# A change to a kernel

A Trainium2 kernel in Tile for eight cores. Each change is traced through the code before it is run; then its result is given, and at the end why.

## The inputs

From the reference program:

~~~python
D_MODEL = 2048
BATCH = 1
SEQ = 512
DEPTH = 2
D_FOURIER = D_MODEL // 4
FOURIER_GROUP = 128
N_FOURIER_GROUPS = D_FOURIER // FOURIER_GROUP
D_DIFF = D_MODEL // 2
DIFF_HEAD_DIM = 128
DIFF_HALF_DIM = DIFF_HEAD_DIM // 2
N_DIFF_HEADS = D_DIFF // DIFF_HEAD_DIM
D_GMLP = D_MODEL - D_FOURIER - D_DIFF
GMLP_GROUP = 128
N_GMLP_GROUPS = D_GMLP // GMLP_GROUP
CHUNK = 128
SPLIT_SIZES = (D_FOURIER, D_FOURIER, D_DIFF, D_DIFF, D_DIFF, D_DIFF, D_GMLP, D_GMLP, D_GMLP)
D_IN = sum(SPLIT_SIZES)
N_BUCKETS = 32
MAX_DISTANCE = 128
Q_BLOCK = 128
EPS = 1e-6
kernel_name = "hybrid_fourier_diffattn_sgu_encoder"
_drawn_inputs = setup_float32
def setup_float32(seed: int = 0) -> dict:
    key = jax.random.key(0)
    ks = jax.random.split(key, 13)
    nrm = jax.random.normal
    x = nrm(ks[0], (BATCH, SEQ, D_MODEL), jnp.float32)
    w_in = nrm(ks[1], (DEPTH, D_MODEL, D_IN), jnp.float32) * D_MODEL ** -0.5
    pre_gain = 1.0 + 0.02 * nrm(ks[2], (DEPTH, D_MODEL), jnp.float32)
    post_gain = 1.0 + 0.02 * nrm(ks[3], (DEPTH, D_MODEL), jnp.float32)
    w_fourier = nrm(ks[4], (DEPTH, D_FOURIER, D_FOURIER), jnp.float32) * D_FOURIER ** -0.5
    lambda_qk = 0.1 * nrm(ks[5], (DEPTH, 4, DIFF_HALF_DIM), jnp.float32)
    diff_out_gain = 1.0 + 0.02 * nrm(ks[6], (DEPTH, D_DIFF), jnp.float32)
    sg_v_gain = 1.0 + 0.02 * nrm(ks[7], (DEPTH, D_GMLP), jnp.float32)
    w_spatial = nrm(ks[8], (DEPTH, N_GMLP_GROUPS, CHUNK, CHUNK), jnp.float32) * CHUNK ** -0.5
    b_spatial = 1.0 + 0.02 * nrm(ks[9], (DEPTH, N_GMLP_GROUPS, CHUNK), jnp.float32)
    w_out = nrm(ks[10], (DEPTH, D_MODEL, D_MODEL), jnp.float32) * D_MODEL ** -0.5
    rel_bias = 0.5 * nrm(ks[11], (N_BUCKETS, N_DIFF_HEADS), jnp.float32)
    return {"x": x, "w_in": w_in, "pre_gain": pre_gain, "post_gain": post_gain,
            "w_fourier": w_fourier, "lambda_qk": lambda_qk, "diff_out_gain": diff_out_gain,
            "sg_v_gain": sg_v_gain, "w_spatial": w_spatial, "b_spatial": b_spatial,
            "w_out": w_out, "rel_bias": rel_bias}
def setup_float32(seed=0):
    import zlib
    import numpy as np
    out = dict(_drawn_inputs(seed))
    spreads = {}
    factors = {}
    for name, (base, spread) in spreads.items():
        noise = np.random.default_rng([zlib.crc32(name.encode()), seed]).standard_normal(out[name].shape)
        drawn = base * np.exp(spread * noise) if base else spread * noise
        out[name] = __import__('jax').numpy.asarray(drawn.astype(out[name].dtype))
    for name, factor in factors.items():
        out[name] = (out[name] * factor).astype(out[name].dtype)
    return out
def setup_inputs():
    return {k: jnp.asarray(v).astype(jnp.bfloat16) for k, v in setup_float32(0).items()}
~~~

## The kernel

This version passes the check below. Lines that stand in the diff are not repeated here, as marked.

~~~python
import math
import numpy as np
import ml_dtypes
import concourse.bass as bass
from concourse import mybir
BF = mybir.dt.bfloat16
F32 = mybir.dt.float32
ACT = mybir.ActivationFunctionType
ALU = mybir.AluOpType
AX = mybir.AxisListType
GROUPS = [list(range(8))]
EPS = 1e-6
def input_shard_spec():
    return {}
def _consts():
    bf = ml_dtypes.bfloat16
    n = np.arange(128)
    ang = 2 * np.pi * ((n[:, None] * n[None, :]) % 128) / 128
    cg, sg = np.cos(ang), np.sin(ang)
    cs = [np.concatenate([cg[:, h * 64:h * 64 + 64], -sg[:, h * 64:h * 64 + 64]], 1) for h in range(2)]
    rel = np.arange(1024) - 511
    a = np.abs(rel)
    large = 8 + np.array([int(np.floor(8 * math.log2(max(v, 1) / 8) / 4 + 1e-9)) if v >= 8 else 0 for v in a])
    bucket = np.where(rel > 0, 16, 0) + np.where(a < 8, a, np.minimum(large, 15))
    onehot = np.zeros((128, 1024))
    onehot[bucket[:1023], np.arange(1023)] = 1.0
    kc = np.concatenate([np.eye(128), cs[0], cs[1]], 1).astype(bf)
    oh = onehot[:32].astype(bf)
    s = np.arange(512)
    sang = 2 * np.pi * ((s[:, None] * s[None, :]) % 512) / 512
    c, sn = np.cos(sang).reshape(4, 128, 512), np.sin(sang).reshape(4, 128, 512)
    dft = np.stack([c, sn]).transpose(2, 0, 1, 3).reshape(128, 4096).astype(bf)
    return kc, oh, dft
def kernel(tc, ins, outs):
    nc = tc.nc
    kc_np, oh_np, dft_np = _consts()
    kc_d = nc.inline_tensor(kc_np, name="kconst")
    oh_d = nc.inline_tensor(oh_np, name="ohconst")
    dft_d = nc.inline_tensor(dft_np, name="dftconst")
    pid = nc.sync.partition_id()
    gpid = nc.gpsimd.partition_id()
    x = ins["x"]
    w_in, w_out = ins["w_in"], ins["w_out"]
    with (
        tc.sbuf_pool(name="const", bufs=1) as cp,
        tc.sbuf_pool(name="work", bufs=2) as wp,
        tc.psum_pool(name="ps", bufs=1) as pp,
        tc.tile_pool(name="dram", bufs=1, space=bass.MemoryType.DRAM) as dp,
# ... lines 49 to 56 stand in the diff
        xt = ct([128, 4, 2048], BF, "xt", tag="big")
        xv = x[0].rearrange("(t p) d -> p t d", p=128)
        W, Wo = [], []
        for l in range(2):
            share = {"vu1": "wq0", "g21": "wtk0", "bg1": "wk0"}
            W.append({n: ct([128, 16, 256 if n == "tk" else 128], BF, f"w{n}{l}", tag=share.get(f"{n}{l}"))
                      for n in ("k", "tk", "q", "vu", "g2", "bg")})
            Wo.append(ct([128, 2, 8, 256], BF, f"wo{l}"))
# ... lines 65 to 74 stand in the diff
            for n in names:
                if n in ("q", "k", "bg"):
                    load_cols(w[n], l, pid * 128 + {"q": 1024, "k": 2048, "bg": 4096}[n], 128)
                elif n == "tk":
                    load_cols(w[n][:, :, 128:192], l, pid * 64, 64)
                    load_cols(w[n][:, :, 0:128], l, pid * 128 + 3072, 128)
                    load_cols(w[n][:, :, 192:256], l, pid * 64 + 5632, 64)
                elif n == "vu":
                    load_cols(w[n][:, :, 0:64], l, oth * 64 + 5632, 64)
                    load_cols(w[n][:, :, 64:128], l, pid * 64 + 5120, 64)
                else:
                    load_cols(w[n][:, :, 0:64], l, pid * 64 + 512, 64)
                    load_cols(w[n][:, :, 64:128], l, pid * 64 + 6144, 64)
        def load_wo(l):
            o = w_out[l]
            col = bass.ds(pid * 256, 256)
# ... lines 91 to 130 stand in the diff
        ones_bf = ct([128, 128], BF, "ones_bf")
        nc.vector.memset(ones_bf[:], 1.0)
        ones_f = ct([128, 128], F32, "ones_f")
        nc.vector.memset(ones_f[:], 1.0)
        epst = ct([128, 1], F32, "epst")
# ... lines 136 to 143 stand in the diff
        pvp = pmm((128, 22), BF)
        nc.tensor.transpose(pvp[:], stg[:], ident[0:22, 0:22])
        pv = ct([128, 22], F32, "pv")
        nc.vector.tensor_copy(pv[:], pvp[:])
        def rsq(out, in_, scale):
            nc.scalar.activation(out, in_, ACT.Ln, scale=scale, bias=epst[0:in_.shape[0], :])
            nc.scalar.activation(out, out, ACT.Exp, scale=-0.5)
        rtok = [ct([128, 4], F32, f"rtok{l}") for l in range(2)]
        rbc = [ct([128, 512], F32, f"rbc{l}") for l in range(2)]
        xT = [ct([128, 16, 256], BF, f"xT{s}") for s in range(2)]
        hg = [ct([128, 8, 2, 256], BF, f"hg{s}", tag=f"xT{s}") for s in range(2)]
# ... lines 155 to 169 stand in the diff
            rp = pmm((128, 256))
            for u in range(2):
                dgx = wp.tile([128, 128], F32, name="dgx")
# ... lines 173 to 183 stand in the diff
            kT[l] = ct([128, 512], BF, f"kT{l}", tag="kT")
            v[l] = ct([128, 4, 128], BF, f"v{l}", tag="v")
            a[l] = ct([128, 4, 64], BF, f"a{l}", tag="a")
            vs[l] = ct([128, 4, 64], BF, f"vs{l}", tag="vs")
            vg[l] = ct([128, 4, 64], BF, f"vg{l}", tag="vg")
            vu[l] = ct([128, 512], BF, f"vu{l}", tag="vu")
            gt[l] = ct([128, 2, 2, 256], BF, f"gt{l}", tag="gt")
            sown[l] = ct([128, 4], F32, f"sown{l}", tag="sown")
            uvg[l] = ct([128, 8, 512], BF, f"uvg{l}", tag="big")
            yg[l] = [[ct([128, 8, 256], BF, f"yg{l}{s}{h}", tag=f"yg{s}{h}") for h in range(2)] for s in range(2)]
        def feat(n, l, s):
            ps = pmm((128, 256))
            for k in range(16):
                nc.tensor.matmul(ps[:], W[l][n][:, k, :], hT(l, k, s), start=(k == 0), stop=(k == 15))
            return ps
        def sl(s):
            return slice(s * 256, (s + 1) * 256)
        def p_k(l, s):
            ps = feat("k", l, s)
            nc.vector.tensor_tensor(kT[l][:, sl(s)], ps[:], rbc[l][:, sl(s)], op=ALU.mult)
        def p_q(l, s):
            ps = feat("q", l, s)
            nc.vector.scalar_tensor_tensor(qT[l][:, sl(s)], ps[:], 0.125, rbc[l][:, sl(s)], op0=ALU.mult, op1=ALU.mult)
        def p_tok(l, s):
            for t in (2 * s, 2 * s + 1):
                ps = pmm((128, 256))
                o = (t % 2) * 128
                for k in range(16):
                    nc.tensor.matmul(ps[:], hT(l, k, s)[:, o:o + 128], W[l]["tk"][:, k, :], start=(k == 0), stop=(k == 15))
                rt = rtok[l][:, t:t + 1]
                nc.scalar.activation(v[l][:, t, :], ps[:, 0:128], ACT.Copy, scale=rt)
                nc.vector.tensor_scalar(a[l][:, t, :], ps[:, 128:192], rt, None, op0=ALU.mult)
                nc.vector.tensor_scalar(vs[l][:, t, :], ps[:, 192:256], rt, None, op0=ALU.mult)
        def dft_seq(l):
            ps = pmm()
            for h in range(2):
# ... lines 220 to 285 stand in the diff
            for u in range(2):
                ts = slice(u * 128, (u + 1) * 128)
                nc.tensor.matmul(ps[64:128, ts], vg[l][:, 2 * s + u, :], wsT[l][:], start=True, stop=False)
# ... lines 289 to 296 stand in the diff
            nc.tensor.matmul(so[:], ones_bf[:], sqb[:], start=True, stop=True)
            og = wp.tile([128, 256], F32, name="og")
            nc.vector.scalar_tensor_tensor(og[:], o[:], gl[:, l:l + 1], gt[l][:, s, 1, :], op0=ALU.mult, op1=ALU.mult)
            ro = wp.tile([128, 256], F32, name="ro")
# ... lines 301 to 344 stand in the diff
                nc.tensor.matmul(ps[:, u:u + 1], st[:, u * 128:(u + 1) * 128], ones_bf[0:8, 0:1], start=True, stop=True)
            rsq(rtok[1][:, 2 * s:2 * s + 2], ps[:], 1.0 / 2048)
        def resid_tok(s):
            for j in range(2):
                ps = pmm((128, 256))
                for u in range(2):
                    t = 2 * s + u
# ... lines 352 to 391 stand in the diff
        for h in range(2):
            ps = pmm()
            nc.tensor.matmul(ps[:], relbb[:], oh[:, h * 512:(h + 1) * 512], start=True, stop=True)
            nc.vector.tensor_copy(drow[:, h * 512:(h + 1) * 512], ps[:])
        dscr = dp.tile([128, 1024], BF, name="dscr")
        gq.dma_start(out=dscr[:], in_=drow[:])
# ... lines 398 to 403 stand in the diff
        nc.vector.reduce_sum(lsum[:], lprod[:], axis=AX.X)
        lexp = ct([128, 2, 2], F32, "lexp")
        nc.scalar.activation(lexp[:], lsum[:], ACT.Exp)
        neglam = ct([128, 2], F32, "neglam")
        nc.vector.tensor_tensor(neglam[:], lexp[:, :, 1], lexp[:, :, 0], op=ALU.subtract)
        gl = ct([128, 2], F32, "gl")
        for l in range(2):
            li = 0.8 - 0.6 * math.exp(-0.3 * l)
            nc.vector.tensor_scalar(neglam[:, l:l + 1], neglam[:, l:l + 1], -li, None, op0=ALU.add)
            nc.vector.tensor_scalar(gl[:, l:l + 1], pv[:, 20 + l:21 + l], 1.0 - li, None, op0=ALU.mult)
        pgg = ct([128, 2], F32, "pgg")
        nc.vector.tensor_tensor(pgg[:], pv[:, 16:18], pv[:, 18:20], op=ALU.mult)
        wsT, pq = [], []
        for l in range(2):
            ps = pmm((128, 128), BF)
            nc.tensor.transpose(ps[:], ws[:, l, :], ident)
            t_ = ct([128, 128], BF, f"wsT{l}")
            nc.vector.tensor_copy(t_[:], ps[:])
            wsT.append(t_)
            pqt = ct([128, 8, 64], BF, f"pq{l}")
            ps = pmm((128, 8, 64))
            for r in range(8):
                nc.tensor.matmul(ps[:, r, :], kc[:, 128 + 128 * (r % 2):256 + 128 * (r % 2)], wf[:, l, r // 2, :], start=True, stop=True)
# ... lines 427 to 438 stand in the diff
        for j in range(2):
            ps = pmm((128, 512), BF)
            for t in range(4):
# ... lines 442 to 473 stand in the diff
~~~

## The check

Each version is built for the chip and then run in the instruction-level simulator with its race detector on. The run must end, and the outputs must be finite and agree with the reference within bounds. A version can fail by a data race, a semaphore race, a deadlock, NaN or inf, wrong values, a read of memory that it has not written, or a refusal by the build. The simulator fills memory that was never written with NaN and refuses most reads of bytes that still belong to an earlier tile. Tile gives a tile its slot at its first write; tiles of one tag take their slots in the order in which the code first writes them, while other ready work may be reordered; a deadlock over slots is found when the kernel is built.

## Change 1, to the kernel above

~~~diff
--- before.py
+++ after.py
@@ -49,8 +49,8 @@
     ):
         def ct(shape, dt, name, tag=None, bufs=1):
             return cp.tile(shape, dt, name=name, tag=tag or name, bufs=bufs)
-        def pmm(shape=(128, 512), dt=F32):
-            return pp.tile(list(shape), dt, name="pmm", tag="mm", bufs=2)
+        def pmm(shape=(128, 512), dt=F32, tag="mm"):
+            return pp.tile(list(shape), dt, name="p" + tag, tag=tag, bufs={"mm": 3, "lg": 2}[tag])
         kc = ct([128, 384], BF, "kc")
         nc.sync.dma_start(out=kc[:], in_=kc_d[:, :])
         ident = kc[:, 0:128]
@@ -65,10 +65,15 @@
         dft = ct([128, 2, 4, 512], BF, "dft")
         def load_x(t):
             nc.sync.dma_start(out=xt[:, t, :], in_=xv[:, t, :])
+        paced = []
         def load_cols(dst, l, col, n):
             v = w_in[l].rearrange("(t p) c -> p t c", p=128)
             for h in range(2):
-                nc.sync.dma_start(out=dst[:, h * 8:h * 8 + 8, :], in_=v[:, h * 8:h * 8 + 8, bass.ds(col, n)])
+                d = nc.sync.dma_start(out=dst[:, h * 8:h * 8 + 8, :], in_=v[:, h * 8:h * 8 + 8, bass.ds(col, n)])
+                if l == 1:
+                    if len(paced) >= 2:
+                        tc.add_manual_dep(d.ins, paced[-2].ins.name, mybir.DependencyInfo(mybir.DependencyClass.Sync, mybir.DependencyReason.DATA), reason="pace")
+                    paced.append(d)
         oth = pid + 1 - 2 * (pid % 2)
         def load_w(l, names):
             w = W[l]
@@ -91,40 +96,38 @@
             nc.sync.dma_start(out=Wo[l][0:64, 0, :, :], in_=o[0:512, :].rearrange("(r p) c -> p r c", p=64)[:, :, col])
             nc.sync.dma_start(out=Wo[l][64:128, 0, :, :], in_=o[1536:2048, :].rearrange("(r p) c -> p r c", p=64)[:, :, col])
             nc.sync.dma_start(out=Wo[l][:, 1, :, :], in_=o[512:1536, :].rearrange("(r p) c -> p r c", p=128)[:, :, col])
+        stg = ct([22, 128], BF, "stg")
+        nc.sync.dma_start(out=stg[0:16, :], in_=ins["pre_gain"][0].rearrange("(k p) -> k p", p=128))
         load_x(0)
+        nc.sync.dma_start(out=stg[16:18, :], in_=ins["pre_gain"][1].rearrange("(k p) -> k p", p=128)[bass.ds(pid * 2, 2), :])
+        nc.sync.dma_start(out=stg[18:20, :], in_=ins["post_gain"][0].rearrange("(k p) -> k p", p=128)[bass.ds(pid * 2, 2), :])
+        nc.sync.dma_start(out=stg[20:22, :], in_=ins["diff_out_gain"][:, bass.ds(pid * 128, 128)])
         load_x(1)
         load_w(0, ["k"])
         load_x(2)
         load_x(3)
-        load_w(0, ["tk", "q"])
+        load_w(0, ["tk"])
         nc.sync.dma_start(out=dft[:], in_=dft_d[:, :].rearrange("p (a t s) -> p a t s", a=2, t=4))
-        load_w(0, ["vu", "g2", "bg"])
+        load_w(0, ["q", "vu", "g2", "bg"])
         load_wo(0)
-        load_w(1, ["k", "tk", "q", "vu", "g2", "bg"])
-        load_wo(1)
-        stg = ct([22, 128], BF, "stg")
+        relb = ct([32, 1], BF, "relb")
         gq = nc.gpsimd
-        gq.dma_start(out=stg[0:16, :], in_=ins["pre_gain"][0].rearrange("(k p) -> k p", p=128))
-        gq.dma_start(out=stg[16:18, :], in_=ins["pre_gain"][1].rearrange("(k p) -> k p", p=128)[bass.ds(gpid * 2, 2), :])
-        gq.dma_start(out=stg[18:20, :], in_=ins["post_gain"][0].rearrange("(k p) -> k p", p=128)[bass.ds(gpid * 2, 2), :])
-        gq.dma_start(out=stg[20:22, :], in_=ins["diff_out_gain"][:, bass.ds(gpid * 128, 128)])
-        relb = ct([32, 1], BF, "relb")
         gq.dma_start(out=relb[:], in_=ins["rel_bias"][:, bass.ds(gpid, 1)])
         oh = ct([32, 1024], BF, "oh", tag="fin")
         gq.dma_start(out=oh[:], in_=oh_d[:, :])
-        lqk = ct([128, 2, 4, 64], BF, "lqk")
-        gq.dma_start(out=lqk[:], in_=ins["lambda_qk"][:, :, :].partition_broadcast(128))
         wf = ct([128, 2, 4, 64], BF, "wf")
         ws = ct([128, 2, 128], BF, "ws")
         bsr = ct([1, 2, 128], BF, "bsr")
         vgain = ct([128, 2, 64], BF, "vgain")
         pg1 = ct([128, 256], BF, "pg1")
         xown = ct([128, 4, 256], BF, "xown", tag="x1t")
+        lqk = ct([128, 2, 4, 64], BF, "lqk")
         for l in range(2):
             gq.dma_start(out=wf[:, l], in_=ins["w_fourier"][l].rearrange("(g p) c -> p g c", p=128)[:, :, bass.ds(gpid * 64, 64)])
             gq.dma_start(out=ws[:, l, :], in_=ins["w_spatial"][l, bass.ds(gpid // 2, 1), :, :].rearrange("a p q -> p (a q)"))
             gq.dma_start(out=bsr[:, l, :], in_=ins["b_spatial"][l, bass.ds(gpid // 2, 1), :])
             gq.dma_start(out=vgain[:, l, :], in_=ins["sg_v_gain"][l, bass.ds(gpid * 64, 64)].partition_broadcast(128))
+        gq.dma_start(out=lqk[:], in_=ins["lambda_qk"][:, :, :].partition_broadcast(128))
         gq.dma_start(out=pg1[:], in_=ins["post_gain"][1, bass.ds(gpid * 256, 256)].partition_broadcast(128))
         gq.dma_start(out=xown[:], in_=xv[:, :, bass.ds(gpid * 256, 256)])
         nc.scalar.preload_act_table_set("natural_log_exp_and_others")
@@ -136,8 +139,8 @@
         nc.vector.memset(epst[:], EPS)
         warm = ct([128, 512], BF, "warm", tag="rz")
         nc.vector.memset(warm[:], 0.0)
-        wps = pp.tile([128, 512], F32, name="wps", tag="z", bufs=2)
-        for i in range(12):
+        wps = pp.tile([128, 512], F32, name="wps", tag="z", bufs=1)
+        for i in range(8):
             nc.tensor.matmul(wps[:], ones_bf[:], warm[:], start=True, stop=True)
         identf = ct([128, 128], F32, "identf")
         nc.vector.tensor_copy(identf[:], ident)
@@ -155,15 +158,28 @@
         def hT(l, k, s):
             return xT[s][:, k, :] if l == 0 else hg[s][:, k // 2, k % 2, :]
         ss0 = ct([128, 4], F32, "ss0")
+        def sumsq(t):
+            if t % 2 == 0:
+                sq = W[1]["k"]
+                nc.scalar.activation(sq[:].rearrange("p k c -> p (k c)"), xt[:, t, :], ACT.Square, accum_out=ss0[:, t:t + 1])
+            else:
+                sq = W[1]["q"]
+                nc.vector.scalar_tensor_tensor(sq[:].rearrange("p k c -> p (k c)"), xt[:, t, :], 1.0, xt[:, t, :], op0=ALU.mult, op1=ALU.mult, accum_out=ss0[:, t:t + 1])
         def prep_x(s):
-            for t in (2 * s, 2 * s + 1):
-                sq = wp.tile([128, 2048], BF, name="sqx", tag="junk", bufs=1)
-                nc.scalar.activation(sq[:], xt[:, t, :], ACT.Square, accum_out=ss0[:, t:t + 1])
-            for d in range(16):
-                ps = pmm((128, 256), BF)
+            for b in range(4):
+                ps = pmm((128, 4, 256), BF, tag="mm" if b < 2 else "lg")
                 for u in range(2):
-                    nc.tensor.transpose(ps[:, u * 128:(u + 1) * 128], xt[:, 2 * s + u, d * 128:(d + 1) * 128], ident)
-                nc.vector.tensor_scalar(xT[s][:, d, :], ps[:], pv[:, d:d + 1], None, op0=ALU.mult)
+                    for d in range(4):
+                        dd = b * 4 + d
+                        nc.tensor.transpose(ps[:, d, u * 128:(u + 1) * 128], xt[:, 2 * s + u, dd * 128:(dd + 1) * 128], ident)
+                for d in range(4):
+                    dd = b * 4 + d
+                    if d % 2 == 0:
+                        nc.vector.tensor_scalar(xT[s][:, dd, :], ps[:, d, :], pv[:, dd:dd + 1], None, op0=ALU.mult)
+                    else:
+                        nc.scalar.activation(xT[s][:, dd, :], ps[:, d, :], ACT.Copy, scale=pv[:, dd:dd + 1])
+            for u in range(2):
+                sumsq(2 * s + u)
         def prep_r(s):
             ts = slice(2 * s, 2 * s + 2)
             rsq(rtok[0][:, ts], ss0[:, ts], 1.0 / 2048)
@@ -173,11 +189,11 @@
                 nc.vector.tensor_scalar(dgx[:], identf[:], rtok[0][:, 2 * s + u:2 * s + u + 1], None, op0=ALU.mult)
                 nc.tensor.matmul(rp[:, u * 128:(u + 1) * 128], ones_f[:], dgx[:], start=True, stop=True)
             nc.vector.tensor_copy(rbc[0][:, s * 256:(s + 1) * 256], rp[:])
-        def allgather(dst, src, pat="R p f -> S p R f"):
-            with tc.collective(replica_groups=GROUPS, shared_outs=[dst], sems=1) as cc:
-                (recv,) = cc.sems
-                inc = cc.remote_dma_broadcast_einops(dst, src, remote_sem=recv, repeat=pat)
-                cc.wait_inc(recv, inc, acquire=[dst])
+        def coll(stream, outs_):
+            return tc.collective(replica_groups=GROUPS, shared_outs=outs_, sems=len(outs_), stream=stream)
+        def bc(cc, i, dst, src, pat="R p f -> S p R f"):
+            inc = cc.remote_dma_broadcast_einops(dst, src, remote_sem=cc.sems[i], repeat=pat)
+            cc.wait_inc(cc.sems[i], inc, acquire=[dst])
         qT, kT, v, a, vs, vg, vu, gt, uvg, sown, yg = ({} for _ in range(11))
         for l in range(2):
             qT[l] = ct([128, 512], BF, f"qT{l}", tag="qT")
@@ -220,66 +236,78 @@
                 for t in range(4):
                     nc.tensor.matmul(ps[64 * h:64 * h + 64, :], a[l][:, t, :], dft[:, h, t, :], start=(t == 0), stop=(t == 3))
             uv = ct([128, 512], BF, f"uv{l}", tag="uv")
-            nc.vector.tensor_copy(uv[:], ps[:])
-            allgather(uvg[l][:], uv[:])
+            nc.vector.tensor_copy(uv[:, 0:256], ps[:, 0:256])
+            nc.scalar.copy(uv[:, 256:512], ps[:, 256:512])
+            with coll("u", [uvg[l][:]]) as cc:
+                bc(cc, 0, uvg[l][:], uv[:])
+        sqo = {}
         def p_vu(l, s):
             ps = feat("vu", l, s)
             nc.vector.tensor_tensor(vu[l][:, sl(s)], ps[:], rbc[l][:, sl(s)], op=ALU.mult)
-            sqo = wp.tile([64, 256], BF, name="sqo")
-            nc.scalar.activation(sqo[:], vu[l][0:64, sl(s)], ACT.Square)
+            sqo[l, s] = wp.tile([64, 256], BF, name="sqo")
+            nc.scalar.activation(sqo[l, s][:], vu[l][0:64, sl(s)], ACT.Square)
+        def p_vg(l, s):
+            for t in (2 * s, 2 * s + 1):
+                jv = wp.tile([128, 64], BF, name="jv")
+                nc.vector.scalar_tensor_tensor(jv[:], vs[l][:, t, :], 1.0, vs[l][:, t, :], op0=ALU.mult, op1=ALU.mult, accum_out=sown[l][:, t:t + 1])
             so = pmm((128, 2))
             so_ = sown[l][:, 2 * s:2 * s + 2]
             for u in range(2):
-                t = 2 * s + u
-                nc.tensor.matmul(so[:, u:u + 1], sqo[:, u * 128:(u + 1) * 128], ones_bf[0:64, 0:1], start=True, stop=True)
-                jv = wp.tile([128, 64], BF, name="jv")
-                nc.vector.scalar_tensor_tensor(jv[:], vs[l][:, t, :], 1.0, vs[l][:, t, :], op0=ALU.mult, op1=ALU.mult, accum_out=sown[l][:, t:t + 1])
+                nc.tensor.matmul(so[:, u:u + 1], sqo[l, s][:, u * 128:(u + 1) * 128], ones_bf[0:64, 0:1], start=True, stop=True)
             nc.vector.tensor_tensor(so_, so_, so[:], op=ALU.add)
             rsq(so_, so_, 1.0 / 128)
             for t in (2 * s, 2 * s + 1):
                 nc.vector.scalar_tensor_tensor(vg[l][:, t, :], vs[l][:, t, :], sown[l][:, t:t + 1], vgain[:, l, :], op0=ALU.mult, op1=ALU.mult)
-        def p_gates(l, s):
-            g = gt[l][:, s]
-            for h, n in enumerate(("g2", "bg")):
-                ps = feat(n, l, s)
-                nc.vector.tensor_tensor(g[:, h, :], ps[:], rbc[l][:, sl(s)], op=ALU.mult)
-            xc = wp.tile([128, 2, 256], F32, name="xc", tag="f5", bufs=3)
+        def p_gate(l, s, h):
+            g = gt[l][:, s, h, :]
+            ps = feat(("g2", "bg")[h], l, s)
+            nc.vector.tensor_tensor(g, ps[:], rbc[l][:, sl(s)], op=ALU.mult)
+            xc = wp.tile([128, 256], F32, name="xc", tag="f5", bufs=4)
             nc.vector.tensor_scalar(xc[:], g, -40.0, None, op0=ALU.max)
             nc.scalar.activation(xc[:], xc[:], ACT.Exp, scale=-1.0)
             nc.scalar.activation(xc[:], xc[:], ACT.Ln, bias=1.0)
-            sg = wp.tile([128, 2, 256], BF, name="sg")
+            sg = wp.tile([128, 256], BF, name="sg")
             nc.scalar.activation(sg[:], xc[:], ACT.Exp, scale=-1.0)
             nc.vector.tensor_tensor(g, g, sg[:], op=ALU.mult)
-            nc.vector.tensor_tensor(g[64:128, 0, :], g[64:128, 0, :], vu[l][64:128, sl(s)], op=ALU.mult)
-        def attn(l, s):
-            o = pp.tile([128, 256], F32, name="po", tag="o", bufs=1)
-            for u in range(2):
-                i = 2 * s + u
-                qs = slice(i * 128, (i + 1) * 128)
-                nl = wp.tile([128, 2, 512], F32, name="nl")
-                nm = wp.tile([128, 2], F32, name="nm")
-                p = wp.tile([128, 2, 512], BF, name="p")
-                sm = wp.tile([128, 2], F32, name="sm")
+            if h == 0:
+                nc.vector.tensor_tensor(g[64:128, :], g[64:128, :], vu[l][64:128, sl(s)], op=ALU.mult)
+        P = {}
+        def qk(l, i):
+            qs = slice(i * 128, (i + 1) * 128)
+            nl = wp.tile([128, 2, 512], F32, name="nl")
+            nm = wp.tile([128, 2], F32, name="nm")
+            p = wp.tile([128, 2, 512], BF, name="p")
+            sm = wp.tile([128, 2], F32, name="sm")
+            lgs = []
+            for c in range(2):
+                cs = slice(64 * c, 64 * c + 64)
+                lgs.append(pmm(tag="lg"))
+                nc.tensor.matmul(lgs[c][:], qT[l][cs, qs], kT[l][cs, :], start=True, stop=True)
+            for c in range(2):
+                nc.vector.tensor_tensor_reduce(nl[:, c, :], lgs[c][:], tb[:, 384 - 128 * i:896 - 128 * i], -1.0, 3e38, ALU.add, ALU.min, nm[:, c:c + 1])
+                nc.scalar.activation(p[:, c, :], nl[:, c, :], ACT.Exp, bias=nm[:, c:c + 1], scale=-1.0, accum_out=sm[:, c:c + 1])
+            nc.vector.reciprocal(sm[:], sm[:])
+            dg = wp.tile([128, 2, 128], BF, name="dg")
+            nc.vector.tensor_scalar(dg[:, 0, :], ident, sm[:, 0:1], None, op0=ALU.mult)
+            nc.vector.tensor_scalar(dg[:, 1, :], ident, sm[:, 1:2], neglam[:, l:l + 1], op0=ALU.mult, op1=ALU.mult)
+            P[l, i] = [p, dg]
+        def wt(l, i):
+            p, dg = P[l, i]
+            w = pp.tile([128, 4, 128], F32, name="pwt", tag="wt", bufs=1)
+            for kb in range(4):
                 for c in range(2):
-                    cs = slice(64 * c, 64 * c + 64)
-                    lg = pp.tile([128, 512], F32, name="lg", tag="lg", bufs=2)
-                    nc.tensor.matmul(lg[:], qT[l][cs, qs], kT[l][cs, :], start=True, stop=True)
-                    nc.vector.tensor_tensor_reduce(nl[:, c, :], lg[:], tb[:, 384 - 128 * i:896 - 128 * i], -1.0, 3e38, ALU.add, ALU.min, nm[:, c:c + 1])
-                    nc.scalar.activation(p[:, c, :], nl[:, c, :], ACT.Exp, bias=nm[:, c:c + 1], scale=-1.0, accum_out=sm[:, c:c + 1])
-                nc.vector.reciprocal(sm[:], sm[:])
-                dg = wp.tile([128, 2, 128], BF, name="dg")
-                nc.vector.tensor_scalar(dg[:, 0, :], ident, sm[:, 0:1], None, op0=ALU.mult)
-                nc.vector.tensor_scalar(dg[:, 1, :], ident, sm[:, 1:2], neglam[:, l:l + 1], op0=ALU.mult, op1=ALU.mult)
-                wt = pp.tile([128, 4, 128], F32, name="pwt", tag="wt", bufs=1)
-                for kb in range(4):
-                    for c in range(2):
-                        nc.tensor.matmul(wt[:, kb, :], p[:, c, kb * 128:(kb + 1) * 128], dg[:, c, :], start=(c == 0), stop=(c == 1))
-                wts = wp.tile([128, 4, 128], BF, name="wts")
-                nc.scalar.copy(wts[:], wt[:])
-                for kb in range(4):
-                    nc.tensor.matmul(o[:, u * 128:(u + 1) * 128], v[l][:, kb, :], wts[:, kb, :], start=(kb == 0), stop=(kb == 3))
-            return o
-        def y_ac(l, s):
+                    nc.tensor.matmul(w[:, kb, :], p[:, c, kb * 128:(kb + 1) * 128], dg[:, c, :], start=(c == 0), stop=(c == 1))
+            wts = wp.tile([128, 4, 128], BF, name="wts")
+            nc.scalar.copy(wts[:], w[:])
+            P[l, i] = wts
+        O = {}
+        def pv_(l, i):
+            s, u = i // 2, i % 2
+            if u == 0:
+                O[l, s] = pp.tile([128, 256], F32, name="po", tag="o", bufs=1)
+            for kb in range(4):
+                nc.tensor.matmul(O[l, s][:, u * 128:(u + 1) * 128], v[l][:, kb, :], P[l, i][:, kb, :], start=(kb == 0), stop=(kb == 3))
+        def y_ac(l, s, cc):
             ps = pmm((128, 256))
             for r in range(8):
                 nc.tensor.matmul(ps[0:64, :], pq[l][:, r, :], uvg[l][:, r, sl(s)], start=(r == 0), stop=(r == 7))
@@ -289,8 +317,9 @@
                 nc.tensor.matmul(ps[64:128, ts], ones_bf[0:1, 0:64], bsr[:, l, :], start=False, stop=True)
             yac = wp.tile([128, 256], BF, name="yac")
             nc.vector.tensor_tensor(yac[:], ps[:], gt[l][:, s, 0, :], op=ALU.mult)
-            allgather(yg[l][s][0][:], yac[:])
-        def y_b(l, s, o):
+            bc(cc, 0, yg[l][s][0][:], yac[:])
+        def y_b(l, s, cc):
+            o = O[l, s]
             sqb = wp.tile([128, 256], BF, name="sqb")
             nc.scalar.activation(sqb[:], o[:], ACT.Square)
             so = pmm((128, 256))
@@ -301,44 +330,57 @@
             rsq(ro[:], so[:], 1.0 / 128)
             yb = wp.tile([128, 256], BF, name="yb")
             nc.vector.tensor_tensor(yb[:], og[:], ro[:], op=ALU.mult)
-            allgather(yg[l][s][1][:], yb[:])
-        def pz():
-            return pp.tile([128, 512], F32, name="pz", tag="z", bufs=2)
-        def colsum(src, name):
+            bc(cc, 1, yg[l][s][1][:], yb[:])
+        def ycoll(l, s):
+            return coll(s, [yg[l][s][h][:] for h in range(2)])
+        Z = {}
+        def outp(l, s, h):
+            if h == 0:
+                Z[l, s] = pp.tile([128, 2, 256], F32, name="pz", tag="z", bufs=1)
+            z = Z[l, s]
+            for j in range(2):
+                js = slice(j * 128, (j + 1) * 128)
+                for r in range(8):
+                    y = yg[l][s][h][:, r, :]
+                    w = Wo[l][:, h, r, :]
+                    nc.tensor.matmul(z[:, j, :], w[:, js] if l == 0 else y[:, js], y if l == 0 else w,
+                                     start=(h == 0 and j == 0 and r == 0), stop=(h == 1 and r == 7), skip_group_check=True)
+        def colsum_a(src):
+            sq = wp.tile([128, 2, 256], BF, name="sqz")
+            nc.scalar.activation(sq[:], src, ACT.Square)
+            return sq
+        def colsum_b(sq, name, cc, i):
             ps = pmm((1, 256))
             for j in range(2):
-                sq = wp.tile([128, 256], BF, name="sqz")
-                nc.scalar.activation(sq[:], src[j], ACT.Square)
-                nc.tensor.matmul(ps[:], ones_bf[:, 0:1], sq[:], start=(j == 0), stop=(j == 1))
+                nc.tensor.matmul(ps[:], ones_bf[:, 0:1], sq[:, j, :], start=(j == 0), stop=(j == 1))
             s1 = wp.tile([1, 256], BF, name="s1")
             nc.vector.tensor_copy(s1[:], ps[:])
-            st = wp.tile([8, 256], BF, name=name)
-            allgather(st[:], s1[:], pat="R p f -> S (R p) f")
-            return st
+            bc(cc, i, ST[name][:], s1[:], pat="R p f -> S (R p) f")
+        ST = {}
+        def chaincoll(s):
+            for n in ("stz", "stx"):
+                ST[n + str(s)] = wp.tile([8, 256], BF, name=n)
+            return coll(s, [ST[f"stz{s}"][:], hg[s][:].rearrange("p r j f -> p r (j f)"), ST[f"stx{s}"][:]])
         def bcast_rsq(st, out):
             ps = pmm((128, 256))
             nc.tensor.matmul(ps[:], ones_bf[0:8, :], st[:], start=True, stop=True)
             rsq(out, ps[:], 1.0 / 2048)
-        def out0(s):
-            z = [pz() for _ in range(2)]
-            for h in range(2):
-                for j in range(2):
-                    for r in range(8):
-                        nc.tensor.matmul(z[j][:, 0:256], Wo[0][:, h, r, j * 128:(j + 1) * 128], yg[0][s][h][:, r, :],
-                                         start=(h == 0 and r == 0), stop=(h == 1 and r == 7))
-            st = colsum([zz[:, 0:256] for zz in z], "stz")
+        def xg_(s, cc):
+            z = Z[0, s]
             rz = wp.tile([128, 256], F32, name="rz_")
-            bcast_rsq(st, rz[:])
+            bcast_rsq(ST[f"stz{s}"], rz[:])
             xg = wp.tile([128, 2, 256], BF, name="xg")
+            zt = wp.tile([128, 2, 256], F32, name="zt")
             for j in range(2):
-                nc.vector.scalar_tensor_tensor(xg[:, j, :], z[j][:, 0:256], pgg[:, j:j + 1], rz[:], op0=ALU.mult, op1=ALU.mult)
+                nc.vector.scalar_tensor_tensor(xg[:, j, :], z[:, j, :], pgg[:, j:j + 1], rz[:], op0=ALU.mult, op1=ALU.mult)
                 nc.vector.tensor_tensor(xg[:, j, :], xg[:, j, :], xg0[:, j, sl(s)], op=ALU.add)
-            allgather(hg[s][:].rearrange("p r j f -> p r (j f)"), xg[:].rearrange("p j f -> p (j f)"))
+            bc(cc, 1, hg[s][:].rearrange("p r j f -> p r (j f)"), xg[:].rearrange("p j f -> p (j f)"))
             for j in range(2):
-                zt = wp.tile([128, 256], F32, name="zt")
-                nc.vector.scalar_tensor_tensor(zt[:], z[j][:, 0:256], pv[:, 18 + j:19 + j], rz[:], op0=ALU.mult, op1=ALU.mult)
-                nc.vector.tensor_tensor(x1[:, j, sl(s)], x1[:, j, sl(s)], zt[:], op=ALU.add)
-            st = colsum([x1[:, j, sl(s)] for j in range(2)], "stx")
+                nc.vector.scalar_tensor_tensor(zt[:, j, :], z[:, j, :], pv[:, 18 + j:19 + j], rz[:], op0=ALU.mult, op1=ALU.mult)
+                nc.vector.tensor_tensor(x1[:, j, sl(s)], x1[:, j, sl(s)], zt[:, j, :], op=ALU.add)
+            return colsum_a(x1[:, :, sl(s)])
+        def norm1(s):
+            st = ST[f"stx{s}"]
             bcast_rsq(st, rbc[1][:, sl(s)])
             ps = pmm((128, 2))
             for u in range(2):
@@ -352,40 +394,33 @@
                     nc.tensor.transpose(ps[:, u * 128:(u + 1) * 128], x1[:, j, t * 128:(t + 1) * 128], identf[:])
                 nc.vector.tensor_copy(x1t[:, 2 * s:2 * s + 2, j * 128:(j + 1) * 128], ps[:].rearrange("p (t f) -> p t f", t=2))
         ov = outs[0][0].rearrange("(t p) (r f) -> p t r f", p=128, r=8)
-        def out1(s):
-            z = [pz() for _ in range(2)]
-            for h in range(2):
+        def fin_(s):
+            z = Z[1, s]
+            sz = wp.tile([128, 2], F32, name="sz")
+            szg = wp.tile([128, 8, 2], F32, name="szg")
+            fing = ct([128, 8, 512], BF, f"fing{s}", tag=f"xT{s}")
+            with coll(s, [szg[:], fing[:]]) as cc:
                 for u in range(2):
-                    for r in range(8):
-                        nc.tensor.matmul(z[u][:, 0:256], yg[1][s][h][:, r, u * 128:(u + 1) * 128], Wo[1][:, h, r, :],
-                                         start=(h == 0 and r == 0), stop=(h == 1 and r == 7))
-            sz = wp.tile([128, 2], F32, name="sz")
-            for u in range(2):
-                junk = wp.tile([128, 256], BF, name="jz")
-                nc.scalar.activation(junk[:], z[u][:, 0:256], ACT.Square, accum_out=sz[:, u:u + 1])
-            szg = wp.tile([128, 8, 2], F32, name="szg")
-            allgather(szg[:], sz[:])
-            rzt = wp.tile([128, 2], F32, name="rzt")
-            nc.vector.reduce_sum(rzt[:], szg[:].rearrange("p r t -> p t r"), axis=AX.X)
-            rsq(rzt[:], rzt[:], 1.0 / 2048)
-            fin = ct([128, 2, 256], BF, f"fin{s}")
-            for u in range(2):
-                zt = wp.tile([128, 256], F32, name="ztt")
-                nc.vector.scalar_tensor_tensor(zt[:], z[u][:, 0:256], rzt[:, u:u + 1], pg1[:], op0=ALU.mult, op1=ALU.mult)
-                nc.vector.tensor_tensor(fin[:, u, :], x1t[:, 2 * s + u, :], zt[:], op=ALU.add)
-            fing = ct([128, 8, 512], BF, f"fing{s}", tag=f"xT{s}")
-            allgather(fing[:], fin[:].rearrange("p t f -> p (t f)"))
+                    junk = wp.tile([128, 256], BF, name="jz")
+                    nc.scalar.activation(junk[:], z[:, u, :], ACT.Square, accum_out=sz[:, u:u + 1])
+                bc(cc, 0, szg[:], sz[:])
+                rzt = wp.tile([128, 2], F32, name="rzt")
+                nc.vector.reduce_sum(rzt[:], szg[:].rearrange("p r t -> p t r"), axis=AX.X)
+                rsq(rzt[:], rzt[:], 1.0 / 2048)
+                fin = ct([128, 2, 256], BF, f"fin{s}")
+                for u in range(2):
+                    zt = wp.tile([128, 256], F32, name="ztt")
+                    nc.vector.scalar_tensor_tensor(zt[:], z[:, u, :], rzt[:, u:u + 1], pg1[:], op0=ALU.mult, op1=ALU.mult)
+                    nc.vector.tensor_tensor(fin[:, u, :], x1t[:, 2 * s + u, :], zt[:], op=ALU.add)
+                bc(cc, 1, fing[:], fin[:].rearrange("p t f -> p (t f)"))
             fv = fing[:].rearrange("p r (t f) -> p t r f", t=2)
             for u in range(2):
                 nc.sync.dma_start(out=ov[:, 2 * s + u], in_=fv[:, u])
+        pe_order = tc.manual_schedule(engines={mybir.EngineType.PE})
+        pe_order.__enter__()
         prep_x(0)
         prep_r(0)
         p_k(0, 0)
-        prep_x(1)
-        prep_r(1)
-        p_k(0, 1)
-        p_tok(0, 0)
-        p_tok(0, 1)
         relbb = ct([32, 128], BF, "relbb")
         nc.vector.tensor_copy(relbb[:], relb[:].to_broadcast([32, 128]))
         drow = ct([128, 1024], BF, "drow", tag="rz")
@@ -398,6 +433,11 @@
         tb = ct([128, 896], BF, "tb")
         dap = dscr[:]
         gq.dma_start(out=tb[:], in_=bass.AP(dap.tensor, dap.offset + 127, [[1023, 128], [1, 896]]))
+        prep_x(1)
+        prep_r(1)
+        p_k(0, 1)
+        p_tok(0, 0)
+        p_tok(0, 1)
         lprod = ct([128, 2, 2, 64], F32, "lprod")
         nc.vector.tensor_tensor(lprod[:], lqk[:, :, 0:4:2, :], lqk[:, :, 1:4:2, :], op=ALU.mult)
         lsum = ct([128, 2, 2], F32, "lsum")
@@ -427,12 +467,6 @@
             nc.scalar.activation(pqt[:], ps[:], ACT.Copy, scale=1.0 / 256)
             pq.append(pqt)
         dft_seq(0)
-        p_q(0, 0)
-        p_vu(0, 0)
-        p_gates(0, 0)
-        o = attn(0, 0)
-        y_ac(0, 0)
-        y_b(0, 0, o)
         x1 = ct([128, 2, 512], F32, "x1")
         xg0 = ct([128, 2, 512], BF, "xg0")
         x1t = ct([128, 4, 256], F32, "x1t", tag="x1t")
@@ -442,32 +476,93 @@
                 nc.tensor.transpose(ps[:, t * 128:(t + 1) * 128], xown[:, t, j * 128:(j + 1) * 128], ident)
             nc.vector.tensor_copy(x1[:, j, :], ps[:])
             nc.vector.tensor_scalar(xg0[:, j, :], ps[:], pv[:, 16 + j:17 + j], None, op0=ALU.mult)
-        out0(0)
-        p_q(0, 1)
+        p_q(0, 0)
+        p_vu(0, 0)
+        qk(0, 0)
+        p_gate(0, 0, 0)
+        p_vg(0, 0)
+        qk(0, 1)
+        wt(0, 0)
+        p_gate(0, 0, 1)
+        pv_(0, 0)
+        wt(0, 1)
+        with ycoll(0, 0) as cc:
+            y_ac(0, 0, cc)
+            pv_(0, 1)
+            p_q(0, 1)
+            y_b(0, 0, cc)
+        load_w(1, ["k", "tk", "q"])
+        load_w(1, ["bg"])
         p_vu(0, 1)
-        p_gates(0, 1)
-        o = attn(0, 1)
-        y_ac(0, 1)
-        y_b(0, 1, o)
-        p_k(1, 0)
+        outp(0, 0, 0)
+        qk(0, 2)
+        outp(0, 0, 1)
+        with chaincoll(0) as cc:
+            sq = colsum_a(Z[0, 0][:])
+            p_gate(0, 1, 0)
+            colsum_b(sq, "stz0", cc, 0)
+            p_vg(0, 1)
+            qk(0, 3)
+            wt(0, 2)
+            p_gate(0, 1, 1)
+            pv_(0, 2)
+            sq = xg_(0, cc)
+            wt(0, 3)
+            colsum_b(sq, "stx0", cc, 2)
+        load_w(1, ["vu", "g2"])
+        load_wo(1)
+        with ycoll(0, 1) as cc:
+            y_ac(0, 1, cc)
+            pv_(0, 3)
+            norm1(0)
+            p_k(1, 0)
+            y_b(0, 1, cc)
+        p_q(1, 0)
+        outp(0, 1, 0)
+        outp(0, 1, 1)
+        with chaincoll(1) as cc:
+            sq = colsum_a(Z[0, 1][:])
+            p_vu(1, 0)
+            colsum_b(sq, "stz1", cc, 0)
+            p_gate(1, 0, 0)
+            sq = xg_(1, cc)
+            p_gate(1, 0, 1)
+            colsum_b(sq, "stx1", cc, 2)
         p_tok(1, 0)
-        out0(1)
-        p_q(1, 0)
-        p_vu(1, 0)
-        p_gates(1, 0)
+        resid_tok(0)
+        p_vg(1, 0)
+        norm1(1)
+        p_tok(1, 1)
         p_k(1, 1)
-        p_tok(1, 1)
         dft_seq(1)
-        resid_tok(0)
         resid_tok(1)
-        o = attn(1, 0)
-        y_ac(1, 0)
-        y_b(1, 0, o)
-        out1(0)
+        qk(1, 0)
         p_q(1, 1)
+        qk(1, 1)
+        wt(1, 0)
         p_vu(1, 1)
-        p_gates(1, 1)
-        o = attn(1, 1)
-        y_ac(1, 1)
-        y_b(1, 1, o)
-        out1(1)
+        pv_(1, 0)
+        wt(1, 1)
+        with ycoll(1, 0) as cc:
+            y_ac(1, 0, cc)
+            pv_(1, 1)
+            qk(1, 2)
+            p_gate(1, 1, 0)
+            y_b(1, 0, cc)
+        p_vg(1, 1)
+        qk(1, 3)
+        wt(1, 2)
+        p_gate(1, 1, 1)
+        outp(1, 0, 0)
+        pv_(1, 2)
+        wt(1, 3)
+        outp(1, 0, 1)
+        fin_(0)
+        with ycoll(1, 1) as cc:
+            y_ac(1, 1, cc)
+            pv_(1, 3)
+            y_b(1, 1, cc)
+        outp(1, 1, 0)
+        outp(1, 1, 1)
+        fin_(1)
+        pe_order.__exit__(None, None, None)
~~~

### Trace

1. The diff, hunk by hunk.
 - `pmm` gains a tag: "mm" has 3 buffers, "lg" 2.
 - `load_cols` for layer 1 adds a dependency on the DMA two back.
 - `stg` loads move to the sync queue with `pid`; layer 1 loads move far down; `lqk` moves later.
 - `wps` goes to tag "z" with one buffer; warm-up matmuls go from 12 to 8.
 - `sumsq` writes junk into `W[1]["k"]` and `W[1]["q"]`; `prep_x` batches eight transposes per PSUM tile.
 - `allgather` becomes `coll(stream, outs_)` plus `bc(cc, i, ...)`, with several semaphores per collective.
 - `p_vu` splits off `p_vg`; `p_gates` becomes `p_gate` per h; `attn` splits into `qk`, `wt`, `pv_`.
 - `out0`/`out1` become `outp`, `colsum_a/b`, `xg_`, `norm1`, `fin_`; z packs two groups into one bank.
 - The body is reordered and PE follows code order through `manual_schedule`.

2. PSUM space. "mm" 3 + "lg" 2 + "z" 1 + "wt" 1 + "o" 1 = 8 banks of 2 KiB. A `prep_x` tile is 4 x 256 x 2 = 2048 bytes, one bank; `pz` is 2 x 256 x 4 = 2048, one bank. It fits exactly.

3. SBUF. `sqx` (4 KiB) goes; `xc` falls from 3 x 2 to 4 x 1 KiB; `sg` loses 1 KiB; `sqz` gains 1 KiB and `zt` 2 KiB. The total shrinks.

4. Does the packed z accumulate rightly? In `outp`, `start=(h == 0 and j == 0 and r == 0)`. At h=0, j=0, r=0 the first matmul clears the written bits of the bank on all four quadrants. At h=0, j=1, r=0 columns 256-511 have clear bits, so that matmul overwrites. The middle trips add, and h=1, j=1, r=7 adds last. The Trainium skill's PSUM page gives this idiom: `first_mm` on the first matmul issued in the bank only, groups on disjoint columns. Between `outp(1, 0, 0)` and `outp(1, 0, 1)` the PE runs `pv_(1, 2)` and `wt(1, 3)`, which use tags "o" and "wt", other banks. PE order is fixed by `manual_schedule`, so the starter cannot slip behind j=1. Values are sound.

5. In "o", u=0 finishes with `stop=(kb == 3)` before u=1 starts and clears the bits. Cleared bits leave data in place, and no later matmul adds to u=0. Closed.

6. `sumsq` junk. `W[1]["k"]` has tag "wk1" and `W[1]["q"]` tag "wq1"; neither is a shared tag. Each holds 16 x 128 = 2048 columns, matching `xt[:, t, :]`. t=0 and 2 go to ACT, t=1 and 3 to DVE. The real weights come by `load_w(1, ["k", "tk", "q"])`, later in code, so the tracked write-after-write puts the DMA last. `p_k(1, 0)` reads after that. The accumulators write separate F32 columns of `ss0`, and `prep_r` follows in code.

7. Do shared weight slots free in time? `bg1` takes "wk0": last read `p_k(0, 1)`, well before `load_w(1, ["bg"])`. `vu1` takes "wq0": last read `p_q(0, 1)` inside `ycoll(0, 0)`. `g21` takes "wtk0": last read `p_tok(0, 1)`. All three reads precede the loads.

8. Pacing. At the first two DMAs `len(paced)` is 0 and 1, so no edge. The third depends on the first, and the last on the one two before it. With the new instruction as the dependent one, every edge points backward in code. Slot waits from step 7 also point backward, so no cycle. Sync edges between DMAs take nothing from correctness.

9. `prep_x` operands. Transposes write bf16 runs of 128, even and aligned, so pairs land correctly. DVE and ACT both read one bank; within one tile the bank tracker orders the two engines. `scale=pv[:, dd:dd + 1]` is a [128,1] F32 pointer. `pv` is written before the body, from `stg`, whose rows 0-16, 16-18, 18-20, 20-22 are all loaded by the sync queue.

10. One-slot tags across layers, which the new interleaving could break.
 - kT: `p_k(1, 0)` writes first in `ycoll(0, 1)`; the last layer 0 read is `qk(0, 3)`, in `chaincoll(0)`.
 - qT: `p_q(1, 0)` comes later still.
 - v, a, vs: `p_tok(1, 0)`; the last reads are `pv_(0, 3)`, `dft_seq(0)` and `p_vg(0, 1)`, all earlier.
 - vu and gt: `p_vu(1, 0)` and `p_gate(1, 0, 0)` in `chaincoll(1)`; the last layer 0 reads are `p_gate(0, 1, 0)` and `y_b(0, 1)`.
 - vg, sown: `p_vg(1, 0)` follows `y_ac(0, 1)`.
 - big: `uvg[1]` in `dft_seq(1)` follows `y_ac(0, 1)`; `uvg[0]` follows the last `prep_x(1)` read of `xt`.
 No slot waits on a later instruction.

11. Collective outputs claimed possibly at the block's entry. `chaincoll(0)` names `hg[0]`, needing `xT[0]` free: its last read is `p_gate(0, 0, 1)`. `chaincoll(1)` names `hg[1]`: the last read of `xT[1]` is `p_gate(0, 1, 1)`, inside `chaincoll(0)`, hence earlier. `fing0` needs `hg[0]` free: `p_tok(1, 0)` is the last reader, before `fin_(0)`. `fing1` needs `hg[1]` free: `p_gate(1, 1, 1)`, before `fin_(1)`. `yg[1][s]` follows `outp(0, s, 1)`. No block holds a reader of the tile it evicts.

12. Semaphores. Each block asks for `sems=len(outs_)`, and each `bc` uses its own index: 0 and 1 in `ycoll`, 0, 1, 2 in `chaincoll`, 0 and 1 in `fin_`. No index is used twice in a block, so one wait is not fed by two broadcasts. No collective is entered inside another: `dft_seq` stands outside every `with`. How the builder reuses semaphores along one `stream` is not printed; the Trainium skill does not say.

13. Producers under the split. `p_vg` reads `sqo[l, s]`, written by `p_vu`, and `vs` by `p_tok`; for (1,0) the order is `p_vu`, `p_tok`, `p_vg`. `sqo` has two slots and each is read before the second next write. `norm1(0)` writes `rbc[1]` and `rtok[1]` before `p_k(1, 0)` and `p_tok(1, 0)`; `norm1(1)` precedes `p_tok(1, 1)` and `p_k(1, 1)`. `qk(1, 2)` follows `p_q(1, 1)`. `y_b(1, 1)` follows `p_gate(1, 1, 1)`. `resid_tok(1)` follows `xg_(1)`.

14. Rotating tiles under PE order. `p` and `dg` have two slots: qk(0,0), qk(0,1), wt(0,0), wt(0,1), qk(0,2); later `qk(0, 3)` needs p of (0,1), freed by `wt(0, 1)`. `wts` is read by its `pv_` before the second next `wt`. `O[0, 1]` starts in `pv_(0, 2)`, after `y_b(0, 0)`; `O[1, 1]` in `pv_(1, 2)` after `y_b(1, 0)`. `Z[0, 1]` starts after `xg_(0)`, `Z[1, 0]` after `xg_(1)`, `Z[1, 1]` after `fin_(0)`. Code order is feasible for every tag, so fixing PE to it adds no cycle.

15. Weighing. No fault was found in the printed lines. The riskiest new accesses are the second group in the z bank without a start, closed by the single `start` in fixed PE order (step 4), and the early claim of `hg[1]`, closed by `p_gate(0, 1, 1)` standing before `chaincoll(1)`. What remains open is the builder's treatment of streams with several semaphores. The forecast is a pass.

Verdict before the run: it passes the check (chance of passing: 80 in 100).

### Result

The version passed the check.

## Why change 1 passed

A near version read memory that it had not written, or went out of bounds:

~~~text
concourse.bass_interp.WorkerFailure: Worker process crashed during simulation: 1 (exit code 1), 2 (exit code 1), 3 (exit code 1), 4 (exit code 1), 5 (exit code 1), 6 (exit code 1), 7 (exit code 1), 8 (exit code 1)
Worker 1 raised RuntimeError: Attempt to read data for sbuf tensor vs1_233 (id: 66) accessed memory that's potentially conflicting with
- vs0_219 (line 51, id: 52)
(The other workers' errors are in this exception's `raised`, and on stderr.)
~~~

From that version to this one:

~~~diff
--- before.py
+++ after.py
@@ -247,8 +247,8 @@
             sqo[l, s] = wp.tile([64, 256], BF, name="sqo")
             nc.scalar.activation(sqo[l, s][:], vu[l][0:64, sl(s)], ACT.Square)
+        def p_vg(l, s):
             for t in (2 * s, 2 * s + 1):
                 jv = wp.tile([128, 64], BF, name="jv")
                 nc.vector.scalar_tensor_tensor(jv[:], vs[l][:, t, :], 1.0, vs[l][:, t, :], op0=ALU.mult, op1=ALU.mult, accum_out=sown[l][:, t:t + 1])
-        def p_vg(l, s):
             so = pmm((128, 2))
             so_ = sown[l][:, 2 * s:2 * s + 2]
~~~

The easiest place to break was the read of `vs[l]` when layer 1 begins to overlap layer 0. In the near version the `jv` loop, which reads `vs[l][:, t, :]` and writes `sown[l]` through `accum_out`, stood in `p_vu`. In the body `p_vu(1, 0)` runs inside `chaincoll(1)`, while `p_tok(1, 0)`, the only writer of `vs[1]` for s = 0, comes after that block. `vs[0]` and `vs[1]` share tag `vs` with one buffer, and a tile gets its slot at its first write. So `vs[1]` was read before any write, over bytes that still belonged to `vs[0]`. The message names that pair: `vs1_233` against `vs0_219`.

In the passing version the line `def p_vg(l, s):` stands above the loop. `p_vg(1, 0)` comes after `p_tok(1, 0)`, and `p_vg(1, 1)` after `p_tok(1, 1)`. What stays in `p_vu` reads `W[l]["vu"]`, the transposed activations, `rbc[l]` and `vu[l]`, so its place ahead of `p_tok` is harmless: `norm1(0)` has already written `rbc[1]` for s = 0. The rule, that most reads of bytes still owned by an earlier tile are refused, comes from the check, and the message shows this read refused.

On a chip. No chip run of this version is shown, and a pass in the simulator leaves that open.

The trace in hindsight. Step 13 decided it: "for (1,0) the order is `p_vu`, `p_tok`, `p_vg`", with `vs` read only in `p_vg`. Step 11's "`p_tok(1, 0)` is the last reader" of `hg[0]` holds: `p_vu(1, 0)` and `p_gate(1, 0, 1)` read it earlier, inside `chaincoll(1)`, and no s = 0 reader follows `p_tok(1, 0)`. Step 10: "the last layer 0 reads are `p_gate(0, 1, 0)` and `y_b(0, 1)`" holds too. Step 8's "Slot waits from step 7 also point backward" holds. The pass settles step 12's doubt about streams for this checker; step 15 ranked other accesses as riskier than the `vs` read.

To carry over. When a stage is moved ahead of another across layers that share one-slot tags, check every tile the moved function reads against the first write of that layer's tile in the new call order.
